# A change to a kernel

A Trainium2 kernel in Tile. Each change is traced through the code before it is run; then its result is given, and at the end why.

## The inputs

From the reference program:

~~~python
D_MODEL = 1024
BATCH = 1
SEQ = 256
DEPTH = 2
GRID_W = 64
Q_BLOCK = 128
HEAD_DIM = 64
ROPE_THETA = 10000.0
RMS_EPS = 1e-6
LN_EPS = 1e-5
A_HEADS = 4
A_KV_HEADS = 2
B_HEADS = 4
NA_WIN_H = 8
NA_WIN_W = 16
C_HEADS = 4
C_NOPE = 64
C_ROPE = 32
C_V = 64
C_Q_RANK = 192
C_KV_RANK = 128
D_CH = 256
CONV_W = 31
N_BRANCH = 4
MIX_W = 256
D_FF = 2816
N_EXPERTS = 8
TOP_K = 2
D_FF_EXPERT = 3584
ALPHA = (2 * DEPTH) ** 0.25
BETA = (8 * DEPTH) ** -0.25
D_IN = ((A_HEADS + 2 * A_KV_HEADS) * HEAD_DIM + 3 * B_HEADS * HEAD_DIM
        + C_Q_RANK + C_KV_RANK + C_ROPE + 2 * D_CH + N_BRANCH * D_MODEL)
kernel_name = 'hybrid_gated_encoder_block'
~~~

The reference program's inputs, by name, type and shape:

~~~text
x: float32 [1, 256, 1024]
ln_in_g: float32 [1024]
ln_in_b: float32 [1024]
w_in: float32 [2, 1024, 6240]
a_q_norm: float32 [2, 64]
a_k_norm: float32 [2, 64]
b_rpb: float32 [2, 4, 15, 31]
c_q_norm: float32 [2, 192]
c_kv_norm: float32 [2, 128]
c_w_uq: float32 [2, 192, 384]
c_w_ukv: float32 [2, 128, 512]
d_conv_w: float32 [2, 31, 1, 256]
d_conv_b: float32 [2, 256]
d_ln_g: float32 [2, 256]
d_ln_b: float32 [2, 256]
w_branch: float32 [2, 4, 256, 1024]
w_out: float32 [2, 1024, 1024]
ln_mix_g: float32 [2, 1024]
ln_mix_b: float32 [2, 1024]
ffn_w1: float32 [1, 1024, 2816]
ffn_w3: float32 [1, 1024, 2816]
ffn_w2: float32 [1, 2816, 1024]
moe_router: float32 [1, 1024, 8]
moe_w1: float32 [1, 8, 1024, 3584]
moe_w3: float32 [1, 8, 1024, 3584]
moe_w2: float32 [1, 8, 3584, 1024]
ln_ffn_g: float32 [2, 1024]
ln_ffn_b: float32 [2, 1024]
~~~

## The kernel

This version passes the check below. Parts that the changes do not touch are left out, as marked.

~~~python
import math
from contextlib import ExitStack
import numpy as np
import concourse.bass as bass
import concourse.tile as tile
from concourse import mybir
from concourse.bass import ds
from concourse.masks import make_identity
F32 = mybir.dt.float32
# ... lines 10 to 15 stand in the diff
PSUM = bass.MemoryType.PSUM
D = 1024
S = 256
DEPTH = 2
GRID_W = 64
FF = 2816
NE = 8
FFE = 3584
NU = 42
ALPHA = (2 * DEPTH) ** 0.25
LN_EPS = 1e-5
RMS_EPS = 1e-6
# ... lines 28 to 33 stand in the diff
    seq = []
    for l in range(DEPTH):
        for c, n in (("A", 2048), ("Bqk", 2048)):
            seq += [((c, l, u), n) for u in range(2)]
        seq.append((("Bv", l, 0), 2048))
        seq += [(("C", l, u), 1408) for u in range(2)]
        seq += [(("glu", l, u), 2048) for u in range(2)]
        for n in range(4):
            seq += [(("gate", l, n, h, u), 2048) for h in range(2) for u in range(2)]
            seq.append((("branch", l, n), 2048))
        seq += [(("out", l, h, u), 2048) for h in range(2) for u in range(2)]
        if l == 0:
            seq += [(("f1", j, u), 2048) for j in range(FF // 256) for u in range(2)]
            seq += [(("f2", j), 2048) for j in range(FF // 256)]
    place, off = {}, 0
    for k, n in seq:
        place[k] = (off, n)
        off += 128 * n
    return place, off
PLACE, PRE = _units()
def trunk(tc, A, out):
    nc = tc.nc
    ctx = ExitStack()
    pool = lambda name, **kw: ctx.enter_context(tc.tile_pool(name=name, **kw))
# ... lines 58 to 104 stand in the diff
    def mm3(ps, ah, al, bh, bl, start, stop):
        nc.tensor.matmul(ps, ah, bl, start=start, stop=False)
        nc.tensor.matmul(ps, al, bh, start=False, stop=False)
        nc.tensor.matmul(ps, ah, bh, start=False, stop=stop)
    def rsqrt(out, var, scale, eps):
        n = out.shape[-1]
        if scale is None:
            nc.vector.tensor_scalar(out, var, eps, None, op0=ALU.add)
        else:
            nc.vector.tensor_scalar(out, var, scale, eps, op0=ALU.mult, op1=ALU.add)
        nc.gpsimd.tensor_tensor(out, out, nhalf[:, :n], op=ALU.pow)
    def norm(xn, gb):
        st = small.tile([128, 2, 6], F32, name="st")
        for h in range(2):
            nc.vector.bn_stats(st[:, h], xn[:, h * 512:(h + 1) * 512])
        mv = small.tile([128, 2], F32, name="mv")
        nc.vector.bn_aggr(mv, st.rearrange("p a b -> p (a b)"))
        rs = small.tile([128, 1], F32, name="rs")
        rsqrt(rs, mv[:, 1:2], None, LN_EPS)
        for h in range(2):
            c = slice(h * 512, (h + 1) * 512)
            nc.vector.scalar_tensor_tensor(xn[:, c], xn[:, c], mv[:, 0:1], gb[:, 0, c],
# ... lines 127 to 173 stand in the diff
        b = [128, heads, n]
        nc.vector.tensor_tensor(tmp, src, cos[:, None, :].to_broadcast(b), op=ALU.mult)
        bh = [128, heads, h]
        nc.vector.tensor_tensor(dst[:, :, 0:h], src[:, :, h:n], sin[:, None, 0:h].to_broadcast(bh), op=ALU.mult)
        nc.vector.tensor_tensor(dst[:, :, h:n], src[:, :, 0:h], sin[:, None, h:n].to_broadcast(bh), op=ALU.mult)
        nc.vector.tensor_tensor(dst, dst, tmp, op=ALU.add)
    def attend(mp, heads, qk, v, scale, bias, yh, yl):
        for h in heads:
            q, k = qk(h)
            sc = sps.tile([128, 2, S], F32, name="s")
# ... lines 184 to 190 left out
            mx = small.tile([128, 2], F32, name="mx")
            nc.vector.tensor_reduce(mx, sc, axis=AX.X, op=ALU.max)
            nm = small.tile([128, 2], F32, name="nm")
            nc.vector.tensor_scalar(nm, mx, -m, None, op0=ALU.mult)
            sm = small.tile([128, 2], F32, name="sm")
            for t in range(2):
                nc.scalar.activation(p[:, t], sc[:, t], AF.Exp, scale=m, bias=nm[:, t:t + 1],
                                     accum_out=sm[:, t:t + 1])
            rc = small.tile([128, 2], F32, name="rc")
            nc.vector.reciprocal(rc, sm)
            for t in range(2):
                nc.vector.tensor_scalar(p[:, t], p[:, t], rc[:, t:t + 1], None, op0=ALU.mult)
            ptp = trp.tile([128, 2, S], F32, name="tr")
            for t in range(2):
                for kt in range(2):
                    nc.tensor.transpose(ptp[:, kt, t * 128:(t + 1) * 128], p[:, t, kt * 128:(kt + 1) * 128], ident)
            pt = mp.tile([128, 2, S], F32, name="pt", bufs=2)
            nc.scalar.activation(pt, ptp, AF.Copy)
            b = (h % 2) * 64
            yp = trp.tile([128, S], F32, name="tr")
# ... lines 211 to 226 stand in the diff
                nc.scalar.activation(vA[:, t], pa[t][:, 384:512], AF.Copy)
                ms = small.tile([128, 6], F32, name="ms")
                nc.vector.tensor_reduce(ms, sq.rearrange("p (h d) -> p h d", d=64), axis=AX.X, op=ALU.add)
                rsqrt(ms, ms, 1.0 / 64, RMS_EPS)
                xg = mp.tile([128, 384], F32, name="tk", bufs=3)
                nc.vector.tensor_tensor(xg, pa[t][:, 0:384], sm[:, SM_G:SM_G + 384], op=ALU.mult)
                xg = xg.rearrange("p (h d) -> p h d", d=64)
                tmp = sq.rearrange("p (h d) -> p h d", d=64)
                qk = mp.tile([128, 384], F32, name="tk", bufs=3)
                qk3 = qk.rearrange("p (h d) -> p h d", d=64)
                rope(qk3, xg, tmp, kc[:, K_CA + t * 64:K_CA + (t + 1) * 64],
                     kc[:, K_SA + t * 64:K_SA + (t + 1) * 64], 64)
                nc.vector.tensor_tensor(qk3, qk3, ms[:, :, None].to_broadcast([128, 6, 64]), op=ALU.mult)
                ps = trp.tile([128, 3, 128], F32, name="tr")
                for i in range(3):
# ... lines 242 to 252 stand in the diff
            lo64 = lambda h: slice((h // 2) * 64, (h // 2) * 64 + 64)
            attend(mp, range(4), lambda h: (qkA[lo64(h), h % 2], qkA[lo64(h), 2]),
# ... lines 255 to 261 stand in the diff
                nc.scalar.activation(ca[:, t], pc[t][:, :352], AF.Copy)
                sq = mp.tile([128, 384], F32, name="tk", bufs=3)
                rc = small.tile([128, 2], F32, name="rcc")
                nc.vector.scalar_tensor_tensor(sq[:, 0:192], ca[:, t, 0:192], 1.0 / 192, ca[:, t, 0:192],
                                               op0=ALU.mult, op1=ALU.mult, accum_out=rc[:, 0:1])
                nc.vector.scalar_tensor_tensor(sq[:, 192:320], ca[:, t, 192:320], 1.0 / 128, ca[:, t, 192:320],
                                               op0=ALU.mult, op1=ALU.mult, accum_out=rc[:, 1:2])
                rsqrt(rc, rc, None, RMS_EPS)
                nc.vector.tensor_scalar(ca[:, t, 0:192], ca[:, t, 0:192], rc[:, 0:1], None, op0=ALU.mult)
                nc.vector.tensor_scalar(ca[:, t, 192:320], ca[:, t, 192:320], rc[:, 1:2], None, op0=ALU.mult)
                ps = trp.tile([128, 3, 128], F32, name="tr")
# ... lines 273 to 275 left out
                tt = slice(t * 128, (t + 1) * 128)
# ... lines 277 to 282 left out
            for t in range(2):
                tt = slice(t * 128, (t + 1) * 128)
                cos = kc[:, K_CC + t * 32:K_CC + (t + 1) * 32]
                sin = kc[:, K_SC + t * 32:K_SC + (t + 1) * 32]
                pq = mm.tile([128, 512], F32, name="mm")
                nc.tensor.matmul(pq[:, :384], cT[:, 0, tt], cw[:, 0:384], start=True, stop=False)
                nc.tensor.matmul(pq[:, :384], cT[0:64, 1, tt], cw[0:64, 384:768], start=False, stop=True)
                pk = mm.tile([128, 512], F32, name="mm")
# ... lines 291 to 307 left out
                for dst, src in ((qC, qf), (kC, kf)):
                    ps = trp.tile([128, 4, 128], F32, name="tr")
                    for h in range(4):
                        nc.tensor.transpose(ps[0:96, h], src[:, h * 96:(h + 1) * 96], ident)
                    nc.scalar.activation(dst[:, :, tt], ps[0:96], AF.Copy)
            bt = {}
            def bias(h):
                b = mp.tile([128, 2, S], F32, name="bias", bufs=1)
                nc.sync.dma_start(b, A["biasB"][l, h])
                return b
            yB = yT()
# ... lines 319 to 325 stand in the diff
                sg = mp.tile([128, S], F32, name="sg", bufs=2)
                nc.scalar.activation(sg, pg[2 + c], AF.Sigmoid)
# ... lines 328 to 366 stand in the diff
                    nc.scalar.activation(g, g, AF.Sigmoid)
                    gate.append(g)
                if n == 1:
                    yC = yT()
                    attend(mp, range(4), lambda h: (qC[:, h], kC[:, h]),
# ... lines 372 to 379 stand in the diff
                            tt = slice(t * 128, (t + 1) * 128)
                            mm3(ps, yh[:, k, tt], yl[:, k, tt], wh[:, w], wl[:, w], k == 0, k == 1)
                        c = slice(h * 512, (h + 1) * 512)
                        if n == 0:
                            nc.vector.tensor_tensor(merged[:, t, c], ps, gate[h][:, t], op=ALU.mult)
# ... lines 385 to 405 stand in the diff
                    for i in range(2):
                        nc.tensor.transpose(tr[:, i, t * 128:(t + 1) * 128], s[:, i * 128:(i + 1) * 128], ident)
                a = fp.tile([128, 2, S], F32R, name="hh", bufs=nj)
                b = fp.tile([128, 2, S], F32R, name="hl", bufs=nj)
                hilo(a, b, tr)
# ... lines 411 to 536 stand in the diff
                            mm3(ps, xe[:, k, 0, s0:s0 + 128], xe[:, k, 1, s0:s0 + 128], wh[:, w], wl[:, w],
                                k == 0, k == 7)
                    s = swiglu(ep, ps)
# ... lines 540 to 597 stand in the diff
def _constants():
    def table(rot):
        t = np.arange(S)
        nf = rot // 4
        inv = (np.float32(10000.0) ** (-np.arange(nf, dtype=np.float32) / np.float32(nf))).astype(np.float32)
        row = (t // GRID_W).astype(np.float32)
        col = (t % GRID_W).astype(np.float32)
        ang = np.concatenate([row[:, None] * inv, col[:, None] * inv], axis=-1).astype(np.float32)
        return np.cos(ang).astype(np.float32), np.sin(ang).astype(np.float32)
    kc = np.zeros((128, K_N), np.float32)
    for rot, c0, s0 in ((64, K_CA, K_SA), (32, K_CC, K_SC)):
# ... lines 609 to 615 left out
def _layout(inp):
    w_in, w_br, w_out = (np.asarray(inp[k]) for k in ("w_in", "w_branch", "w_out"))
    f1, f3, f2 = (np.asarray(inp[k])[0] for k in ("ffn_w1", "ffn_w3", "ffn_w2"))
# ... lines 619 to 624 left out
    for key, (off, n) in PLACE.items():
        kind = key[0]
        if kind in ("A", "Bqk", "C", "glu"):
            _, l, u = key
# ... lines 629 to 637 left out
        elif kind == "gate":
            _, l, b, h, u = key
# ... lines 640 to 643 left out
        elif kind == "out":
            _, l, h, u = key
            blk = w_out[l, u * 512:(u + 1) * 512, h * 512:(h + 1) * 512]
        elif kind == "f1":
            _, j, u = key
# ... lines 649 to 655 left out
    nj = FFE // 256
    wmoe = np.empty((NE, NU, 128, 2048), np.float32)
# ... lines 658 to 661 left out
    sm = np.zeros((DEPTH, 128, SM_N), np.float32)
# ... lines 663 to 695 left out
    bias = np.full((DEPTH, 4, S, S), -1.0e30, np.float32)
# ... lines 697 to 699 left out
    lnp = np.stack([np.stack([np.asarray(inp[n + "_g"])[l] if l is not None else np.asarray(inp[n + "_g"]),
# ... lines 701 to 718 left out
~~~

## The check

Each version is built for the chip and then run in the instruction-level simulator with its race detector on. The run must end, and the outputs must be finite and agree with the reference within bounds. A version can fail by a data race, a semaphore race, a deadlock, NaN or inf, wrong values, a read of memory that it has not written, or a refusal by the build. The simulator fills memory that was never written with NaN and refuses most reads of bytes that still belong to an earlier tile. Tile gives a tile its slot at its first write; tiles of one tag take their slots in the order in which the code first writes them, while other ready work may be reordered; a deadlock over slots is found when the kernel is built.

## Change 1, to the kernel above

~~~diff
--- before.py
+++ after.py
@@ -10,6 +10,7 @@
 F32R = mybir.dt.float32r
 BF16 = mybir.dt.bfloat16
 I32 = mybir.dt.int32
+U32 = mybir.dt.uint32
 AF = mybir.ActivationFunctionType
 ALU = mybir.AluOpType
 AX = mybir.AxisListType
@@ -28,6 +29,8 @@
 CONV = 31
 PAD = CONV // 2
 CAP = 128
+NR2 = 6
+LAG = 2
 SM_G, SM_CQ, SM_CKV, SM_CW, SM_CB, SM_LG, SM_LB, SM_N = 0, 384, 386, 387, 449, 451, 453, 455
 K_CA, K_SA, K_CC, K_SC, K_IO, K_N = 0, 128, 256, 320, 384, 512
 def _units():
@@ -58,47 +61,52 @@
     cst = pool("cst", bufs=1)
     rawp = pool("raw", bufs=4)
     wp = pool("w", bufs=3)
-    xp = pool("x", bufs=4)
-    xtp = pool("xt", bufs=1)
+    xp = pool("x", bufs=2)
     lnp = pool("ln", bufs=1)
-    small = pool("small", bufs=4)
+    small = pool("small", bufs=2)
     mm = pool("mm", bufs=4, space=PSUM)
     sps = pool("sps", bufs=2, space=PSUM)
     trp = pool("trp", bufs=2, space=PSUM)
     def f(ap):
         return ap.bitcast(F32)
-    gb_t = {}
     def load_gb(i):
         g = lnp.tile([128, 2, D], F32, name="gb")
         src = A["lnp"]
         nc.sync.dma_start(g.rearrange("p a d -> p (a d)"),
                           bass.AP(tensor=src.tensor, offset=src.offset + i * 2 * D,
                                   ap=[[0, 128], [1, 2 * D]]))
-        gb_t[i] = g
-    x_in = []
+        return g
+    x_in = xp.tile([128, 2, D], F32, name="x")
     for t in range(2):
-        xt = xp.tile([128, D], F32, name="x")
-        nc.sync.dma_start(xt, A["x"][t * 128:(t + 1) * 128, :])
-        x_in.append(xt)
-    load_gb(0)
+        nc.sync.dma_start(x_in[:, t], A["x"][t * 128:(t + 1) * 128, :])
+    gb0 = load_gb(0)
     kc = cst.tile([128, K_N], F32, name="kc")
     nc.sync.dma_start(kc, A["kc"])
     ident = cst.tile([128, 128], F32, name="ident")
     make_identity(nc, ident)
+    xh = cst.tile([128, 2, 8, 128], F32R, name="xh")
+    xl = cst.tile([128, 2, 8, 128], F32R, name="xl")
     nhalf = cst.tile([128, 16], F32, name="nhalf")
     nc.vector.memset(nhalf, -0.5)
-    def split(src, n=2048, cols=None):
-        raw = rawp.tile([128, 2048], F32, name="raw")
+    def fetch(src, pool=None, tag="raw", bufs=None, n=2048):
+        raw = (pool or rawp).tile([128, 2048], F32, name="raw", tag=tag, **({"bufs": bufs} if bufs else {}))
         nc.sync.dma_start(raw[:, :n], src)
+        return raw
+    def split(raw, n=2048, parts=2):
         wh = wp.tile([128, 2048], F32R, name="wh")
         wl = wp.tile([128, 2048], F32R, name="wl")
-        nc.scalar.activation(wh[:, :n], raw[:, :n], AF.Copy)
-        nc.vector.tensor_tensor(wl[:, :n], raw[:, :n], f(wh[:, :n]), op=ALU.subtract)
+        for i in range(parts):
+            c = slice(i * n // parts, (i + 1) * n // parts)
+            hilo(wh[:, c], wl[:, c], raw[:, c])
         return wh, wl
+    later = []
     def unit(*key):
+        for _ in range(5):
+            if later:
+                later.pop(0)()
         off, n = PLACE[key]
         src = A["wpre"]
-        return split(bass.AP(tensor=src.tensor, offset=src.offset + off, ap=[[n, 128], [1, n]]), n)
+        return split(fetch(bass.AP(tensor=src.tensor, offset=src.offset + off, ap=[[n, 128], [1, n]]), n=n), n)
     def hilo(hi, lo, src):
         nc.scalar.activation(hi, src, AF.Copy)
         nc.vector.tensor_tensor(lo, src, f(hi), op=ALU.subtract)
@@ -127,47 +135,71 @@
                                            op0=ALU.subtract, op1=ALU.mult)
             nc.vector.scalar_tensor_tensor(xn[:, c], xn[:, c], rs, gb[:, 1, c],
                                            op0=ALU.mult, op1=ALU.add)
-    def residual_norm(x, ps, gb):
-        xn = xp.tile([128, D], F32, name="x")
+    def norm_sums(xn, gb, sums):
+        nm = small.tile([128, 2], F32, name="nmean")
+        nc.vector.tensor_scalar(nm[:, 0:1], sums[:, 0:1], sums[:, 1:2], -1.0 / D, op0=ALU.add, op1=ALU.mult)
+        nc.vector.tensor_scalar(nm[:, 1:2], nm[:, 0:1], 1.0 / 32, None, op0=ALU.mult)
+        vs = small.tile([128, 2], F32, name="vs")
+        rs = small.tile([128, 1], F32, name="rs")
+        half = [slice(h * 512, (h + 1) * 512) for h in range(2)]
+        for h in range(2):
+            sq = sps.tile([128, 512], F32, name="s")
+            nc.scalar.activation(sq, xn[:, half[h]], AF.Square, scale=1.0 / 32, bias=nm[:, 1:2],
+                                 accum_out=vs[:, h:h + 1])
+        for h in range(2):
+            nc.vector.scalar_tensor_tensor(xn[:, half[h]], xn[:, half[h]], nm[:, 0:1], gb[:, 0, half[h]],
+                                           op0=ALU.add, op1=ALU.mult)
+        nc.vector.tensor_scalar(rs, vs[:, 0:1], vs[:, 1:2], LN_EPS, op0=ALU.add, op1=ALU.add)
+        nc.gpsimd.tensor_tensor(rs, rs, nhalf[:, 0:1], op=ALU.pow)
+        for h in range(2):
+            nc.vector.scalar_tensor_tensor(xn[:, half[h]], xn[:, half[h]], rs, gb[:, 1, half[h]],
+                                           op0=ALU.mult, op1=ALU.add)
+            yield half[h]
+    xn_t = [None]
+    def residual_norm(t, x, ps, gb):
+        if t == 0:
+            xn_t[0] = xp.tile([128, 2, D], F32, name="x")
+        xn = xn_t[0][:, t]
         for h in range(2):
             c = slice(h * 512, (h + 1) * 512)
             nc.vector.scalar_tensor_tensor(xn[:, c], x[:, c], ALPHA, ps[h], op0=ALU.mult, op1=ALU.add)
         norm(xn, gb)
         return xn
-    def transposed(src):
-        hi = xtp.tile([128, 8, S], F32R, name="xh")
-        lo = xtp.tile([128, 8, S], F32R, name="xl")
-        for t in range(2):
-            for j in range(2):
-                ps = trp.tile([128, 4, 128], F32, name="tr")
-                for i in range(4):
-                    k = 4 * j + i
-                    nc.tensor.transpose(ps[:, i], src[t][:, k * 128:(k + 1) * 128], ident)
-                c = slice(t * 128, (t + 1) * 128)
-                hilo(hi[:, 4 * j:4 * j + 4, c], lo[:, 4 * j:4 * j + 4, c], ps)
-        return hi, lo
-    def gemm_tok(xh, xl, keys, n):
+    def transposed(t, src):
+        for j in range(2):
+            ps = trp.tile([128, 4, 128], F32, name="tr")
+            for i in range(4):
+                k = 4 * j + i
+                nc.tensor.transpose(ps[:, i], src[:, k * 128:(k + 1) * 128], ident)
+            hilo(xh[:, t, 4 * j:4 * j + 4], xl[:, t, 4 * j:4 * j + 4], ps)
+    def gemm_tok(keys, n, by_tile=False):
         ps = [mm.tile([128, 512], F32, name="mm") for _ in range(2)]
         per = 8 // len(keys)
+        todo = []
         for u, key in enumerate(keys):
-            wh, wl = unit(*key)
-            for t in range(2):
-                c = slice(t * 128, (t + 1) * 128)
-                for i in range(per):
-                    k = u * per + i
-                    w = slice(i * n, (i + 1) * n)
-                    mm3(ps[t][:, :n], xh[:, k, c], xl[:, k, c], wh[:, w], wl[:, w], k == 0, k == 7)
+            w = unit(*key)
+            todo += [(t, u, w) for t in range(2)]
+            if not by_tile:
+                part(todo, ps, per, n)
+                todo = []
+        part(sorted(todo, key=lambda a: a[0]), ps, per, n)
         return ps
-    def gemm_feat(xh, xl, keys):
-        ps = [mm.tile([128, 512], F32, name="mm") for _ in range(4)]
+    def part(todo, ps, per, n):
+        for t, u, (wh, wl) in todo:
+            for i in range(per):
+                k = u * per + i
+                w = slice(i * n, (i + 1) * n)
+                mm3(ps[t][:, :n], xh[:, t, k], xl[:, t, k], wh[:, w], wl[:, w], k == 0, k == 7)
+    def gemm_feat(keys):
+        ps = [mm.tile([128, 2, 128], F32, name="mm") for _ in range(4)]
         for u, key in enumerate(keys):
             wh, wl = unit(*key)
             for b in range(4):
                 for i in range(4):
                     k = u * 4 + i
                     w = slice(i * 512 + b * 128, i * 512 + (b + 1) * 128)
-                    mm3(ps[b][:, :S], wh[:, w], wl[:, w], xh[:, k], xl[:, k], k == 0, k == 7)
-        return [p[:, :S] for p in ps]
+                    mm3(ps[b], wh[:, w], wl[:, w], xh[:, :, k], xl[:, :, k], k == 0, k == 7)
+        return [p.rearrange("p t c -> p (t c)") for p in ps]
     def rope(dst, src, tmp, cos, sin, n):
         h = n // 2
         heads = src.shape[1]
@@ -211,16 +243,20 @@
             for kt in range(2):
                 nc.tensor.matmul(yp[b:b + 64], v(h, kt), pt[:, kt], start=kt == 0, stop=kt == 1)
             hilo(yh[b:b + 64, h // 2], yl[b:b + 64, h // 2], yp[b:b + 64])
-    def mixer(l, x, gb):
+    def mixer(l, xs, gb):
+        x = []
         with tc.tile_pool(name=f"mix{l}", bufs=1, reuse_waits="tile") as mp:
             sm = mp.tile([128, SM_N], F32, name="smc")
             nc.sync.dma_start(sm, A["sm"][l])
-            xh, xl = transposed(x)
+            for t in range(2):
+                x.append(xs(t))
+                transposed(t, x[t])
+            gt = gb()
             yT = lambda: (mp.tile([128, 2, S], F32R, name="yh", bufs=3),
                           mp.tile([128, 2, S], F32R, name="yl", bufs=3))
             qkA = mp.tile([128, 3, S], F32, name="qkA")
             vA = mp.tile([128, 2, 128], F32, name="vA")
-            pa = gemm_tok(xh, xl, [("A", l, 0), ("A", l, 1)], 512)
+            pa = gemm_tok([("A", l, 0), ("A", l, 1)], 512)
             for t in range(2):
                 sq = mp.tile([128, 384], F32, name="tk", bufs=3)
                 nc.scalar.activation(sq, pa[t][:, 0:384], AF.Square)
@@ -242,11 +278,11 @@
                     nc.tensor.transpose(ps[:, i], qk[:, i * 128:(i + 1) * 128], ident)
                 nc.scalar.activation(qkA[:, :, t * 128:(t + 1) * 128], ps, AF.Copy)
             qkB = mp.tile([128, 4, S], F32, name="qkB")
-            pb = gemm_feat(xh, xl, [("Bqk", l, 0), ("Bqk", l, 1)])
+            pb = gemm_feat([("Bqk", l, 0), ("Bqk", l, 1)])
             for b in range(4):
                 nc.scalar.activation(qkB[:, b], pb[b], AF.Copy)
             vB = mp.tile([128, 2, S], F32, name="vB")
-            pv = gemm_tok(xh, xl, [("Bv", l, 0)], 256)
+            pv = gemm_tok([("Bv", l, 0)], 256)
             for t in range(2):
                 nc.scalar.activation(vB[:, t], pv[t][:, :S], AF.Copy)
             yA = yT()
@@ -255,7 +291,7 @@
                    lambda h, kt: vA[:, kt, lo64(h)], 0.125, None, *yA)
             cw = mp.tile([128, 1280], F32, name="cw")
             nc.sync.dma_start(cw, A["cw"][l])
-            pc = gemm_tok(xh, xl, [("C", l, 0), ("C", l, 1)], 352)
+            pc = gemm_tok([("C", l, 0), ("C", l, 1)], 352)
             ca = mp.tile([128, 2, 352], F32, name="ca", tag="ca")
             cT = mp.tile([128, 3, S], F32, name="cT")
             for t in range(2):
@@ -319,7 +355,7 @@
             hb = lambda h: slice((h % 2) * 64, (h % 2) * 64 + 64)
             attend(mp, range(4), lambda h: (qkB[hb(h), h // 2], qkB[hb(h), 2 + h // 2]),
                    lambda h, kt: vB[:, kt, h * 64:(h + 1) * 64], 0.125, bias, *yB)
-            pg = gemm_feat(xh, xl, [("glu", l, 0), ("glu", l, 1)])
+            pg = gemm_feat([("glu", l, 0), ("glu", l, 1)])
             ud = mp.tile([128, 2, S + 2 * PAD], F32, name="ud")
             nc.vector.memset(ud, 0.0)
             for c in range(2):
@@ -328,39 +364,42 @@
                 nc.vector.tensor_tensor(ud[:, c, PAD:PAD + S], pg[c], sg, op=ALU.mult)
             ac = mp.tile([128, 2, S], F32, name="ac", tag="ca")
             for c in range(2):
-                w = lambda k: sm[:, SM_CW + c * CONV + k:SM_CW + c * CONV + k + 1]
-                nc.vector.tensor_scalar(ac[:, c], ud[:, c, 0:S], w(0), sm[:, SM_CB + c:SM_CB + c + 1],
-                                        op0=ALU.mult, op1=ALU.add)
+                w = lambda k, c=c: sm[:, SM_CW + c * CONV + k:SM_CW + c * CONV + k + 1]
+                later.append(lambda c=c, w=w: nc.vector.tensor_scalar(
+                    ac[:, c], ud[:, c, 0:S], w(0), sm[:, SM_CB + c:SM_CB + c + 1], op0=ALU.mult, op1=ALU.add))
                 for k in range(1, CONV):
-                    nc.vector.scalar_tensor_tensor(ac[:, c], ud[:, c, k:k + S], w(k), ac[:, c],
-                                                   op0=ALU.mult, op1=ALU.add)
-            yD = yT()
-            dn = mp.tile([128, 2, S], F32, name="dn", tag="ud")
-            for t in range(2):
-                ps = trp.tile([128, S], F32, name="tr")
-                for c in range(2):
-                    nc.tensor.transpose(ps[:, c * 128:(c + 1) * 128], ac[:, c, t * 128:(t + 1) * 128], ident)
-                st = small.tile([128, 2, 6], F32, name="st")
-                nc.vector.bn_stats(st[:, 0], ps)
-                mv = small.tile([128, 2], F32, name="mv")
-                nc.vector.bn_aggr(mv, st[:, 0])
-                rs = small.tile([128, 1], F32, name="rs")
-                rsqrt(rs, mv[:, 1:2], None, LN_EPS)
-                nc.vector.tensor_scalar(dn[:, t], ps, mv[:, 0:1], rs, op0=ALU.subtract, op1=ALU.mult)
-            for c in range(2):
-                ps = trp.tile([128, S], F32, name="tr")
-                for t in range(2):
-                    nc.tensor.transpose(ps[:, t * 128:(t + 1) * 128], dn[:, t, c * 128:(c + 1) * 128], ident)
-                yd = mp.tile([128, S], F32, name="sg", bufs=2)
-                nc.scalar.activation(yd, ps, AF.Silu, scale=sm[:, SM_LG + c:SM_LG + c + 1],
-                                     bias=sm[:, SM_LB + c:SM_LB + c + 1])
-                hilo(yD[0][:, c], yD[1][:, c], yd)
-            yC = None
+                    later.append(lambda c=c, k=k, w=w: nc.vector.scalar_tensor_tensor(
+                        ac[:, c], ud[:, c, k:k + S], w(k), ac[:, c], op0=ALU.mult, op1=ALU.add))
+            yC = yD = None
             merged = mp.tile([128, 2, D], F32, name="merged")
             for n in range(4):
+                if n == 3:
+                    while later:
+                        later.pop(0)()
+                    yD = yT()
+                    dn = mp.tile([128, 2, S], F32, name="dn", tag="ud")
+                    for t in range(2):
+                        ps = trp.tile([128, S], F32, name="tr")
+                        for c in range(2):
+                            nc.tensor.transpose(ps[:, c * 128:(c + 1) * 128], ac[:, c, t * 128:(t + 1) * 128], ident)
+                        st = small.tile([128, 2, 6], F32, name="st")
+                        nc.vector.bn_stats(st[:, 0], ps)
+                        mv = small.tile([128, 2], F32, name="mv")
+                        nc.vector.bn_aggr(mv, st[:, 0])
+                        rs = small.tile([128, 1], F32, name="rs")
+                        rsqrt(rs, mv[:, 1:2], None, LN_EPS)
+                        nc.vector.tensor_scalar(dn[:, t], ps, mv[:, 0:1], rs, op0=ALU.subtract, op1=ALU.mult)
+                    for c in range(2):
+                        ps = trp.tile([128, S], F32, name="tr")
+                        for t in range(2):
+                            nc.tensor.transpose(ps[:, t * 128:(t + 1) * 128], dn[:, t, c * 128:(c + 1) * 128], ident)
+                        yd = mp.tile([128, S], F32, name="sg", bufs=2)
+                        nc.scalar.activation(yd, ps, AF.Silu, scale=sm[:, SM_LG + c:SM_LG + c + 1],
+                                             bias=sm[:, SM_LB + c:SM_LB + c + 1])
+                        hilo(yD[0][:, c], yD[1][:, c], yd)
                 gate = []
                 for h in range(2):
-                    pg = gemm_tok(xh, xl, [("gate", l, n, h, 0), ("gate", l, n, h, 1)], 512)
+                    pg = gemm_tok([("gate", l, n, h, 0), ("gate", l, n, h, 1)], 512)
                     g = mp.tile([128, 2, 512], F32, name="gate", bufs=3)
                     for t in range(2):
                         nc.scalar.activation(g[:, t], pg[t], AF.Copy)
@@ -372,8 +411,8 @@
                            lambda h, kt: vC[:, kt, h * 64:(h + 1) * 64], 96 ** -0.5, None, *yC)
                 yh, yl = (yA, yB, yC, yD)[n]
                 wh, wl = unit("branch", l, n)
-                for h in range(2):
-                    for t in range(2):
+                for t in range(2):
+                    for h in range(2):
                         ps = mm.tile([128, 512], F32, name="mm")
                         for k in range(2):
                             w = slice(k * D + h * 512, k * D + (h + 1) * 512)
@@ -385,21 +424,26 @@
                         else:
                             nc.vector.tensor_tensor(gate[h][:, t], ps, gate[h][:, t], op=ALU.mult)
                             nc.vector.tensor_tensor(merged[:, t, c], merged[:, t, c], gate[h][:, t], op=ALU.add)
-            mh, ml = transposed([merged[:, 0], merged[:, 1]])
-            po = [gemm_tok(mh, ml, [("out", l, h, 0), ("out", l, h, 1)], 512) for h in range(2)]
-            return [residual_norm(x[t], [po[0][t], po[1][t]], gb) for t in range(2)]
+                    if n == 3:
+                        transposed(t, merged[:, t])
+            po = [gemm_tok([("out", l, h, 0), ("out", l, h, 1)], 512, by_tile=h == 1) for h in range(2)]
+            return lambda t: residual_norm(t, x[t], [po[0][t], po[1][t]], gt)
     def swiglu(fp, ps):
         s = fp.tile([128, 256], F32, name="fs", bufs=2)
         nc.scalar.activation(s, ps[:, 0:256], AF.Silu)
         nc.vector.tensor_tensor(s, ps[:, 256:512], s, op=ALU.mult)
         return s
-    def ffn(x, gb):
+    def ffn(xs, gb):
         with tc.tile_pool(name="ffn", bufs=1, reuse_waits="tile") as fp:
-            xh, xl = transposed(x)
+            x = []
+            for t in range(2):
+                x.append(xs(t))
+                transposed(t, x[t])
+            gt = gb()
             nj = FF // 256
             hh, hl = [], []
             for j in range(nj):
-                ps = gemm_tok(xh, xl, [("f1", j, 0), ("f1", j, 1)], 512)
+                ps = gemm_tok([("f1", j, 0), ("f1", j, 1)], 512)
                 tr = trp.tile([128, 2, S], F32, name="tr")
                 for t in range(2):
                     s = swiglu(fp, ps[t])
@@ -411,126 +455,134 @@
                 hh.append(a)
                 hl.append(b)
             po = [[mm.tile([128, 512], F32, name="mm") for _ in range(2)] for _ in range(2)]
-            for j in range(nj):
-                wh, wl = unit("f2", j)
+            def second(j, t, wh, wl):
+                tt = slice(t * 128, (t + 1) * 128)
+                for h in range(2):
+                    for k in range(2):
+                        w = slice(k * D + h * 512, k * D + (h + 1) * 512)
+                        mm3(po[t][h], hh[j][:, k, tt], hl[j][:, k, tt], wh[:, w], wl[:, w],
+                            j == 0 and k == 0, j == nj - 1 and k == 1)
+            for j in range(nj - 2):
+                w = unit("f2", j)
                 for t in range(2):
-                    tt = slice(t * 128, (t + 1) * 128)
-                    for h in range(2):
-                        for k in range(2):
-                            w = slice(k * D + h * 512, k * D + (h + 1) * 512)
-                            mm3(po[t][h], hh[j][:, k, tt], hl[j][:, k, tt], wh[:, w], wl[:, w],
-                                j == 0 and k == 0, j == nj - 1 and k == 1)
-            return [residual_norm(x[t], po[t], gb) for t in range(2)]
-    def moe(x, gb):
+                    second(j, t, *w)
+            ws = [(j, unit("f2", j)) for j in (nj - 2, nj - 1)]
+            for t in range(2):
+                for j, w in ws:
+                    second(j, t, *w)
+            return lambda t: residual_norm(t, x[t], po[t], gt)
+    def moe(xs, gb):
         with tc.tile_pool(name="moe", bufs=1, reuse_waits="tile") as ep:
+            nj = FFE // 256
+            src = A["wmoe"]
+            ready = {}
+            order = []
+            for j in range(nj + LAG):
+                order += [2 * j, 2 * j + 1] * (j < nj) + [28 + j - LAG] * (j >= LAG)
+            count = [0]
+            places = [(rawp, "raw", None)] * 4 + [(ep, "raw2", NR2)] * NR2 + [(lnp, "gb", None), (xp, "x", None)]
+            def prefetch(i, p, tag, n):
+                ready[0, order[i]] = fetch(src[0, order[i]], p, tag, n)
+            def block(e, i, inner):
+                if inner:
+                    raw = fetch(src[e, i], ep, "raw2", NR2)
+                elif (e, i) in ready:
+                    raw = ready.pop((e, i))
+                else:
+                    n = len(places) - 2
+                    raw = fetch(src[e, i], *places[count[0] % n])
+                    count[0] += 1
+                return split(raw, parts=2 if e == NE - 1 and i in order[-2:] else 1)
             iota = kc[:, K_IO:K_IO + 128]
             rt = ep.tile([128, 8, NE], F32, name="rt")
             nc.sync.dma_start(rt, A["router"])
-            lg = ep.tile([128, 2, NE], F32, name="lg")
-            xT = ep.tile([128, 8, S], F32, name="rxT")
-            for t in range(2):
-                tt = slice(t * 128, (t + 1) * 128)
+            tri = ep.tile([128, 2, 128], BF16, name="tri")
+            nc.vector.memset(tri, 1.0)
+            nc.gpsimd.affine_select(tri[:, 0], tri[:, 0], pattern=[[1, 128]], compare_op=ALU.is_gt, fill=0.0,
+                                    base=0, channel_multiplier=-1)
+            xT = ep.tile([128, 2, 8, 128], F32, name="rxT", tag="xe")
+            sh = [128, 2, NE]
+            pos = ep.tile(sh, F32, name="pos")
+            selb = ep.tile(sh, BF16, name="selb")
+            top = ep.tile(sh, F32, name="top")
+            idx = ep.tile([128, 2, 8], U32, name="idx")
+            oh2 = ep.tile([128, 2, 2, NE], F32, name="oh2")
+            pp = sps.tile([128, 2, NE], F32, name="s")
+            x = []
+            for t in range(2):
+                x.append(xs(t))
+                lps = sps.tile([NE, 128], F32, name="s")
                 for j in range(2):
                     ps = trp.tile([128, 4, 128], F32, name="tr")
                     for i in range(4):
                         k = 4 * j + i
                         nc.tensor.transpose(ps[:, i], x[t][:, k * 128:(k + 1) * 128], ident)
-                    nc.vector.tensor_copy(xT[:, 4 * j:4 * j + 4, tt], ps)
-                ps = sps.tile([128, NE], F32, name="s")
-                for k in range(8):
-                    nc.tensor.matmul(ps, xT[:, k, tt], rt[:, k], start=k == 0, stop=k == 7)
-                nc.vector.tensor_copy(lg[:, t], ps)
-            sh = [128, 2, NE]
-            io8 = ep.tile(sh, F32, name="io8")
-            nc.vector.tensor_scalar(io8, iota[:, None, 0:NE].to_broadcast(sh), float(NE), None, op0=ALU.subtract)
-            oh, mx = [], []
-            cur = lg
-            for r in range(2):
-                m = ep.tile([128, 2], F32, name=f"rm{r}")
-                nc.vector.tensor_reduce(m, cur, axis=AX.X, op=ALU.max)
-                c = ep.tile(sh, F32, name="rcd")
-                nc.vector.tensor_tensor(c, cur, m[:, :, None].to_broadcast(sh), op=ALU.is_equal)
-                nc.vector.tensor_tensor(c, c, io8, op=ALU.mult)
-                i = ep.tile([128, 2], F32, name="ri")
-                nc.vector.tensor_reduce(i, c, axis=AX.X, op=ALU.min)
-                o = ep.tile(sh, F32, name=f"oh{r}")
-                nc.vector.tensor_tensor(o, io8, i[:, :, None].to_broadcast(sh), op=ALU.is_equal)
-                if r == 0:
-                    nx = ep.tile(sh, F32, name="lg2")
-                    nc.vector.scalar_tensor_tensor(nx, o, -3.0e38, cur, op0=ALU.mult, op1=ALU.add)
-                    cur = nx
-                oh.append(o)
-                mx.append(m)
-            sel = ep.tile(sh, F32, name="sel")
-            nc.vector.tensor_tensor(sel, oh[0], oh[1], op=ALU.add)
-            selb = ep.tile(sh, BF16, name="selb")
-            nc.vector.tensor_copy(selb, sel)
-            tri = ep.tile([128, 2, 128], BF16, name="tri")
-            nc.vector.memset(tri, 1.0)
-            nc.gpsimd.affine_select(tri[:, 0], tri[:, 0], pattern=[[1, 128]], compare_op=ALU.is_gt, fill=0.0,
-                                    base=0, channel_multiplier=-1)
-            pp = sps.tile([128, 3, NE], F32, name="s")
-            nc.tensor.matmul(pp[:, 0], tri[:, 0], selb[:, 0], start=True, stop=True)
-            nc.tensor.matmul(pp[:, 1], tri[:, 1], selb[:, 0], start=True, stop=False)
-            nc.tensor.matmul(pp[:, 1], tri[:, 0], selb[:, 1], start=False, stop=True)
-            nc.tensor.matmul(pp[:, 2], tri[:, 1], selb[:, 0], start=True, stop=False)
-            nc.tensor.matmul(pp[:, 2], tri[:, 1], selb[:, 1], start=False, stop=True)
-            pos = ep.tile(sh, F32, name="pos")
-            nc.vector.scalar_tensor_tensor(pos, pp[:, 0:2], 1.0, sel, op0=ALU.add, op1=ALU.mult)
-            nc.vector.tensor_scalar(pos, pos, 1.0, None, op0=ALU.subtract)
-            most = ep.tile([128, 1], F32, name="most")
-            nc.vector.tensor_reduce(most, pp[:, 2], axis=AX.X, op=ALU.max)
-            mosti = ep.tile([128, 1], I32, name="mosti")
-            nc.vector.tensor_copy(mosti, most)
-            over = nc.values_load(mosti[0:1, 0:1], min_val=0, max_val=S)
+                    nc.vector.tensor_copy(xT[:, t, 4 * j:4 * j + 4], ps)
+                    for k in range(4 * j, 4 * j + 4):
+                        nc.tensor.matmul(lps, rt[:, k], xT[:, t, k], start=k == 0, stop=k == 7)
+                lgT = ep.tile([NE, 128], F32, name="lgT", tag="fs", bufs=2)
+                nc.vector.tensor_copy(lgT, lps)
+                lp = trp.tile([128, NE], F32, name="tr")
+                nc.tensor.transpose(lp, lgT, ident[0:NE, 0:NE])
+                lg = ep.tile([128, NE], F32, name="lg", bufs=2)
+                nc.vector.tensor_copy(lg, lp)
+                nc.vector.max(top[:, t], lg)
+                nc.vector.max_index(idx[:, t], top[:, t], lg)
+                sel = ep.tile([128, NE], F32, name="sel", bufs=2)
+                nc.vector.tensor_tensor(oh2[:, t], iota[:, None, 0:NE].to_broadcast([128, 2, NE]),
+                                        idx[:, t, 0:2, None].to_broadcast([128, 2, NE]), op=ALU.is_equal)
+                nc.vector.tensor_tensor(selb[:, t], oh2[:, t, 0], oh2[:, t, 1], op=ALU.add)
+                if t:
+                    nc.tensor.matmul(pp[:, 1], tri[:, 1], selb[:, 0], start=True, stop=False)
+                nc.tensor.matmul(pp[:, t], tri[:, 0], selb[:, t], start=t == 0, stop=True)
+                nc.vector.tensor_tensor(sel, oh2[:, t, 0], oh2[:, t, 1], op=ALU.add)
+                nc.vector.scalar_tensor_tensor(pos[:, t], pp[:, t], 1.0, sel, op0=ALU.add, op1=ALU.mult)
+                nc.vector.tensor_scalar(pos[:, t], pos[:, t], 1.0, None, op0=ALU.subtract)
+                hilo(xh[:, t].rearrange("p k c -> p (k c)"), xl[:, t].rearrange("p k c -> p (k c)"), x[t])
+            for i in range(2):
+                prefetch(5 + NR2 + i, *places[4 + NR2 + i])
             gate = ep.tile(sh, F32, name="egate")
             w2 = ep.tile([128, 2], F32, name="rw2")
             w1 = ep.tile([128, 2], F32, name="rw1")
-            nc.vector.tensor_tensor(w2, mx[1], mx[0], op=ALU.subtract)
-            nc.scalar.activation(w2, w2, AF.Exp)
-            nc.vector.tensor_scalar(w1, w2, 1.0, None, op0=ALU.add)
-            nc.vector.reciprocal(w1, w1)
-            nc.vector.tensor_tensor(w2, w2, w1, op=ALU.mult)
-            for t in range(2):
-                nc.vector.tensor_scalar(gate[:, t], oh[0][:, t], w1[:, t:t + 1], None, op0=ALU.mult)
-                nc.vector.scalar_tensor_tensor(gate[:, t], oh[1][:, t], w2[:, t:t + 1], gate[:, t],
-                                               op0=ALU.mult, op1=ALU.add)
-            xh = xtp.tile([128, 2, D], F32R, name="xh")
-            xl = xtp.tile([128, 2, D], F32R, name="xl")
-            acc = []
-            for t in range(2):
-                hilo(xh[:, t], xl[:, t], x[t])
-                a = xp.tile([128, D], F32, name="x")
-                nc.scalar.mul(a, x[t], ALPHA)
-                acc.append(a)
+            acc = x
+            sums = ep.tile([128, 2, 2], F32, name="sums")
+            def weights(*_):
+                nc.vector.tensor_tensor(w2, top[:, :, 1], top[:, :, 0], op=ALU.subtract)
+                nc.scalar.activation(w2, w2, AF.Exp)
+                nc.vector.tensor_scalar(w1, w2, 1.0, None, op0=ALU.add)
+                nc.vector.reciprocal(w1, w1)
+                nc.vector.tensor_tensor(w2, w2, w1, op=ALU.mult)
+                for t in range(2):
+                    nc.vector.tensor_scalar(gate[:, t], oh2[:, t, 0], w1[:, t:t + 1], None, op0=ALU.mult)
+                    nc.vector.scalar_tensor_tensor(gate[:, t], oh2[:, t, 1], w2[:, t:t + 1], gate[:, t],
+                                                   op0=ALU.mult, op1=ALU.add)
+                    nc.scalar.mul(x[t], x[t], ALPHA)
             def gather(e, ne, off):
                 n = 128 * ne
-                oh = ep.tile([128, 2, 256], F32R, name="ohe", bufs=2)
+                oh = ep.tile([128, 2, 256], F32R, name="ohe")
                 for t in range(2):
                     for i in range(ne):
                         nc.vector.tensor_scalar(oh[:, t, i * 128:(i + 1) * 128], iota, float(off),
                                                 pos[:, t, e + i:e + i + 1], op0=ALU.add, op1=ALU.is_equal)
                 xe = ep.tile([128, 8, 2, 256], F32R, name="xe")
                 for k in range(8):
-                    ps = sps.tile([128, 2, 256], F32, name="s")
-                    for b, src in enumerate((xh, xl)):
+                    ps = mm.tile([128, 2, 256], F32, name="mm")
+                    for b, a in enumerate((xh, xl)):
                         for t in range(2):
-                            nc.tensor.matmul(ps[:, b, :n], src[:, t, k * 128:(k + 1) * 128], oh[:, t, :n],
+                            nc.tensor.matmul(ps[:, b, :n], a[:, t, k], oh[:, t, :n],
                                              start=t == 0, stop=t == 1)
                     if k % 2:
                         nc.scalar.activation(xe[:, k, :, :n], ps[:, :, :n], AF.Copy)
                     else:
                         nc.vector.tensor_copy(xe[:, k, :, :n], ps[:, :, :n])
                 return oh, xe
-            nj = FFE // 256
-            src = A["wmoe"]
-            def expert(e, oh, xe, s0):
-                moe_unit = lambda i: split(src[e, i])
-                hp = []
-                for j in range(nj):
+            def expert(e, oh, xe, s0, before=None, following=None, inner=False):
+                ohT = ep.tile([128, 2, 128], F32R, name="ohT")
+                py = [sps.tile([128, 512], F32, name="s") for _ in range(2)]
+                def first(j):
                     ps = mm.tile([128, 512], F32, name="mm")
                     for u in range(2):
-                        wh, wl = moe_unit(2 * j + u)
+                        wh, wl = block(e, 2 * j + u, inner)
                         for i in range(4):
                             k = 4 * u + i
                             w = slice(i * 512, (i + 1) * 512)
@@ -540,58 +592,82 @@
                     tr = trp.tile([128, 2, 128], F32, name="tr")
                     for i in range(2):
                         nc.tensor.transpose(tr[:, i], s[:, i * 128:(i + 1) * 128], ident)
-                    h = ep.tile([128, 2, 2, 128], F32R, name="eh", bufs=nj + 2)
+                    h = ep.tile([128, 2, 2, 128], F32R, name="eh", bufs=3)
                     hilo(h[:, 0], h[:, 1], tr)
-                    hp.append(h)
-                ohT = ep.tile([128, 2, 128], F32R, name="ohT", bufs=2)
-                tr = trp.tile([128, 2, 128], F32, name="tr")
-                for t in range(2):
-                    nc.tensor.transpose(tr[:, t], f(oh[:, t, s0:s0 + 128]), ident)
-                nc.scalar.activation(ohT, tr, AF.Copy)
-                py = [sps.tile([128, 512], F32, name="s") for _ in range(2)]
+                    return h
+                def second(j, h):
+                    wh, wl = block(e, 28 + j, inner)
+                    for half in range(2):
+                        for k in range(2):
+                            w = slice(k * D + half * 512, k * D + (half + 1) * 512)
+                            mm3(py[half], h[:, 0, k], h[:, 1, k], wh[:, w], wl[:, w],
+                                j == 0 and k == 0, j == nj - 1 and k == 1)
+                hs = []
                 for j in range(nj):
-                    wh, wl = moe_unit(28 + j)
-                    for h in range(2):
-                        for k in range(2):
-                            w = slice(k * D + h * 512, k * D + (h + 1) * 512)
-                            mm3(py[h], hp[j][:, 0, k], hp[j][:, 1, k], wh[:, w], wl[:, w],
-                                j == 0 and k == 0, j == nj - 1 and k == 1)
-                yh = ep.tile([128, D], F32R, name="eyh")
-                yl = ep.tile([128, D], F32R, name="eyl")
+                    if j == 1 and before:
+                        before()
+                    hs.append(first(j))
+                    if j == 2:
+                        tr = trp.tile([128, 2, 128], F32, name="tr")
+                        for t in range(2):
+                            nc.tensor.transpose(tr[:, t], f(oh[:, t, s0:s0 + 128]), ident)
+                        nc.scalar.activation(ohT, tr, AF.Copy)
+                    if j >= LAG:
+                        second(j - LAG, hs[j - LAG])
+                if following:
+                    following()
+                for j in range(nj - LAG, nj):
+                    second(j, hs[j])
+                y = ep.tile([128, 2, D], F32R, name="ey", tag="raw2" if inner else "ey", bufs=NR2 if inner else None)
                 for h in range(2):
                     c = slice(h * 512, (h + 1) * 512)
-                    hilo(yh[:, c], yl[:, c], py[h])
-                for t in range(2):
-                    for h in range(2):
-                        c = slice(h * 512, (h + 1) * 512)
-                        ps = mm.tile([128, 512], F32, name="mm")
-                        nc.tensor.matmul(ps, ohT[:, t], yl[:, c], start=True, stop=False)
-                        nc.tensor.matmul(ps, ohT[:, t], yh[:, c], start=False, stop=True)
-                        nc.vector.scalar_tensor_tensor(acc[t][:, c], ps, gate[:, t, e:e + 1], acc[t][:, c],
-                                                       op0=ALU.mult, op1=ALU.add)
-            for e in range(0, NE, 2):
-                if e == 4:
-                    with tc.If(over > CAP):
-                        for g in range(0, NE, 2):
-                            oh, xe = gather(g, 2, CAP)
-                            for i in range(2):
-                                expert(g + i, oh, xe, i * 128)
-                oh, xe = gather(e, 2, 0)
-                for i in range(2):
-                    expert(e + i, oh, xe, i * 128)
-            for t in range(2):
-                norm(acc[t], gb)
-            return acc
-    for t in range(2):
-        norm(x_in[t], gb_t[0])
-    x = x_in
+                    hilo(y[:, 0, c], y[:, 1, c], py[h])
+                def add(*ts):
+                    for t in ts or range(2):
+                        for h in range(2):
+                            c = slice(h * 512, (h + 1) * 512)
+                            ps = mm.tile([128, 512], F32, name="mm")
+                            nc.tensor.matmul(ps, ohT[:, t], y[:, 1, c], start=True, stop=False)
+                            nc.tensor.matmul(ps, ohT[:, t], y[:, 0, c], start=False, stop=True)
+                            nc.vector.scalar_tensor_tensor(acc[t][:, c], ps, gate[:, t, e:e + 1], acc[t][:, c],
+                                                           op0=ALU.mult, op1=ALU.add,
+                                                           accum_out=sums[:, t, h:h + 1])
+                return add
+            cur = [gather(0, 2, 0)]
+            add = weights
+            for e in range(NE):
+                nxt = None
+                if e % 2 and e + 1 < NE:
+                    nxt = lambda e=e: cur.append(gather(e + 1, 2, 0))
+                if e == NE - 1:
+                    gt = gb()
+                add = expert(e, *cur[e // 2], (e % 2) * 128, add, nxt)
+            add()
+            pc = sps.tile([128, NE], F32, name="s")
+            for t in range(2):
+                nc.tensor.matmul(pc, tri[:, 1], selb[:, t], start=t == 0, stop=t == 1)
+            most = ep.tile([128, 1], F32, name="most")
+            nc.vector.tensor_reduce(most, pc, axis=AX.X, op=ALU.max)
+            mosti = ep.tile([128, 1], I32, name="mosti")
+            nc.vector.tensor_copy(mosti, most)
+            over = nc.values_load(mosti[0:1, 0:1], min_val=0, max_val=S)
+            with tc.If(over > CAP):
+                for g in range(0, NE, 2):
+                    oh, xe = gather(g, 2, CAP)
+                    for i in range(2):
+                        expert(g + i, oh, xe, i * 128, inner=True)()
+            for t in range(2):
+                for c in norm_sums(acc[t], gt, sums[:, t]):
+                    nc.sync.dma_start(out[t * 128:(t + 1) * 128, c], acc[t][:, c])
+    def first(t):
+        norm(x_in[:, t], gb0)
+        return x_in[:, t]
+    xs = first
     for l in range(DEPTH):
-        load_gb(1 + 2 * l)
-        x = mixer(l, x, gb_t[1 + 2 * l])
-        load_gb(2 + 2 * l)
-        x = ffn(x, gb_t[2]) if l % 2 == 0 else moe(x, gb_t[4])
-    for t in range(2):
-        nc.sync.dma_start(out[t * 128:(t + 1) * 128, :], x[t])
+        xs = mixer(l, xs, lambda l=l: load_gb(1 + 2 * l))
+        if l % 2 == 0:
+            xs = ffn(xs, lambda: load_gb(2))
+    moe(xs, lambda: load_gb(4))
     ctx.close()
 def _halves(n):
     return np.concatenate([np.arange(0, n, 2), np.arange(1, n, 2)])
~~~

### Trace

1. The hunks, in order.
- Constants: `U32`, `NR2 = 6`, `LAG = 2`.
- Pools: `xp` 4 → 2 bufs with `[128, 2, D]` tiles; `xtp` removed; `small` 4 → 2; `xh`, `xl` become single `cst` tiles; `fetch` and `split` separate; `later` queue drained five at a time in `unit`.
- `norm_sums` is new; `residual_norm` runs per `t`; `transposed` writes the shared `xh`/`xl`; `gemm_tok` gains `by_tile`; `gemm_feat` uses `[128, 2, 128]` outputs.
- `mixer` takes lazy `xs`, `gb`; call sites drop arguments.
- The convolution is deferred; the `yD` block moves to `n == 3`.
- The branch loop becomes t-outer; `transposed(t, merged[:, t])` at `n == 3`.
- `ffn`: lazy input, last two `f2` units by tile.
- `moe`: new router with `max`/`max_index`, prefetch into tags `gb` and `x`, interleaved `first`/`second`, deferred `add`, `If` moved to the end, `acc = x`.

2. Tag `x`, 2 slots. `x_in` is read last by `residual_norm` of mixer 0, which writes xn1: two live. xn2 takes the slot of `x_in`. xn3 takes that of xn1, whose last read, in the ffn residual, comes earlier. In `moe`, x is xn3 and the other slot is free after the residuals of mixer 1. Two slots are enough.

3. Tag `gb`, 1 slot. `gt = gb()` stands after both `xs(t)` calls, which hold the last reads of the previous `gb`. The release needs nothing that waits on the new load.

4. Tag `mm`, 4 slots. `po` holds all four until the lazy residuals. Between them `transposed` uses `trp`, and the router uses `sps` and `trp`. The next `mm` tile follows both residuals, so no cycle forms.

5. Tags `wh`/`wl`, 3 slots. `by_tile` holds two units at once, and so does `ws`. Two is below three. Accumulation flags: in `part` sorted by t, each `ps[t]` runs k = 0..7 in order in its own tile. In `second`, `stop` comes at j = 10, k = 1, and `ws` keeps j = 9 before 10.

6. Shared `xh`/`xl`. At `n == 3` both `gemm_tok` gate calls precede `transposed(t, merged[:, t])`; no later reader needs the old x. `merged[:, t]` is complete after h = 1 because t is now outer. In `moe`, `xh[:, t]` flattened holds token-major x, and `a[:, t, k]` is columns k·128.., as `gather` needs.

7. The `later` queue holds 2·31 = 62 items. Units for n = 0..2 number 15, giving 75 pops, so the queue empties; the `while later` covers any rest. FIFO order keeps k = 0 first, and `c`, `k`, `w` are bound by defaults. `ac` shares tag `ca`; the printed readers of `ca` precede it. `dn` takes tag `ud` after the last tap.

8. `yT`, 3 slots. The order is now yA, yB, yC (n = 1), yD (n = 3). yA is released after the branch of n = 0, before yD is written. This closes.

9. `small` at 2 bufs. In `attend` each name has one live tile per head; `norm` and `norm_sums` have one `rs` each per call. No third live tile appears.

10. Tag `s`, 2 slots, in the router. `pp` is first written at the end of t = 0, after `lps` of t = 0 was read by `tensor_copy(lgT, lps)`. During t = 1, `pp` and the second `lps` are live: two. `py` takes both after `pos[:, 1]` is computed. `gather` has moved to `mm`, so `following()` does not compete with `py`. The next expert's `py` waits for `hilo(y..., py[h])`, which is earlier in the code.

11. Flags on `pp`. t = 0: `start=True, stop=True` into `pp[:, 0]`, read at once by `pos`. t = 1: `start=True` into `pp[:, 1]`, then `start=False` adds. The Trainium skill, PSUM — Partial Sum Buffer, states that the second start clears bits and not data; the group of `pp[:, 0]` is closed by then. `pp[:, 1]` is count(tile 0) plus the prefix of tile 1, as before.

12. Prefetch indices. `order` starts 0,1,2,3 (j = 0,1), then 4,5,28, 6,7,29, 8,9,30. `places` has 4 + 6 + 2 = 12 entries. i = 0: `prefetch(11, *places[10])` fetches `order[11]` = 9 into tag `gb`. i = 1: `order[12]` = 30 into tag `x`. Both are popped by `block` for expert 0, at `first(4)` and `second(2)`. The `gb` slot frees then, well before `gt = gb()` at e = 7. Other blocks cycle `places[count % 10]`.

13. Tag `xe`. `xT` is 2·8·128·4 = 8 KiB under the tag of `xe` (16 KiB, one slot), last read by the router matmuls before `gather(0)`. For odd e, `following()` comes after `first(13)`, the last reader of `xe`; `oh` (now one slot) was last read at j = 2.

14. `ohT`, `ey`, one slot each. The previous `add` runs at j = 1, and the new `ohT` is written at j = 2. The new `y` is written at the end. `eh` with 3 bufs: at j = 2, h0, h1, h2 are live and `second(0)` frees h0 before h3 is written.

15. `acc = x`. `weights` scales `x[t]` at e = 0, j = 1, after the router and `hilo` read it, and before the first `add` at e = 1. `sums` is written by every `add`; the last one covers every token, since unselected tokens add 0. If `accum_out` sums the written output, as the printed use for `rc` does with `op1=ALU.mult`, `sums` is the row sum per half. In `norm_sums`, Square((x − mean)/32) sums to Σ(x − mean)²/1024, the variance for D = 1024.

16. New operands. `max` over 8 columns gives 8 sorted values, and `top[:, :, 1] − top[:, :, 0]` matches the old `mx[1] − mx[0]`. `is_equal` takes fp32 `iota` and U32 `idx`; the Trainium skill, VectorE: DVE Perf Modes, states that integer operands are converted to fp32. `sq` is an fp32 ScalarE write to PSUM, a 4-byte dtype. `lp` transposes `[8, 128]` with `ident[0:8, 0:8]`.

17. The `If` body. Inner fetches use only `raw2`; `y` takes one of its six slots until `add()`, which follows at once. Tags `wh`, `wl`, `mm`, `s`, `tr`, `xe`, `ohe`, `ohT`, `eh` have no live tile from outside, as `add()` and the read of `pc` precede it. `gt` and `acc` use other tags.

18. SBUF in `moe`, KiB. Lasting pools: `xh`/`xl` 16, `kc` 2, `ident` 0.5, raw 32, w 48, x 16, gb 8, about 123 with `small`. `ep`: raw2 48, xe 16, ey 8, eh 6, ohe 2, fs 2, ohT 1, tri 0.5, small tiles about 1: 84.5. The total is near 207.5, against about 208 usable. In bytes: lasting 16384 + 2048 + 512 + 64 + 32768 + 49152 + 16384 + 8192 = 125504; `small` 2·(64 + 11·32) = 832; `ep` large 85504; `rt` 256, pos/top/idx/egate 256, selb 32, oh2 128, lg and sel 128, five at 32 = 160, sum 960. Total 212800, against about 208 KiB: a margin of at most 192 bytes. Lines 184–190 and others are left out, and the `mix1` pool closes before `ep` is filled. The mixer shrinks in `small` and keeps x at 16 KiB.

19. No certain fault was found. The largest risk is the space total of step 18, which fits by 192 bytes on the printed tiles, so a refusal is possible. The riskiest new access is the prefetch into tag `gb`, closed by `ready.pop((e, i))` at expert 0, ahead of `gt = gb()`. The forecast is a pass.

Verdict before the run: it passes the check (chance of passing: 62 in 100).

### Result

The version passed the check.

## Why change 1 passed

A near version deadlocked:

~~~text
DeadlockException: Deadlock detected!
Tile ohe_7358 (needed by I-7359, InstTensorScalarPtr from kernel.py::565) is waiting for a slot of tag 'ohe' (without tag= or offset=, a tile's tag is its name) of pool 'moe' (bufs=1); all of that tag's slots are held by ohe_5506.
Tile raw_5799 (needed by I-5800, InstDMACopy from kernel.py::93) is waiting for a slot of tag 'gb' of pool 'ln' (bufs=1); all of that tag's slots are held by raw_5498.
Tile raw_5859 (needed by I-5860, InstDMACopy from kernel.py::93) is waiting for a slot of tag 'x' of pool 'x' (bufs=2); all of that tag's slots are held by raw_5500, x_5392.
[cut]
~~~

From that version to this one:

~~~diff
--- before.py
+++ after.py
@@ -490,5 +490,5 @@
                     raw = ready.pop((e, i))
                 else:
-                    n = len(places) - 2 if e == NE - 1 else len(places)
+                    n = len(places) - 2
                     raw = fetch(src[e, i], *places[count[0] % n])
                     count[0] += 1
@@ -652,5 +652,5 @@
             nc.vector.tensor_copy(mosti, most)
             over = nc.values_load(mosti[0:1, 0:1], min_val=0, max_val=S)
-            if 0:
+            with tc.If(over > CAP):
                 for g in range(0, NE, 2):
                     oh, xe = gather(g, 2, CAP)
~~~

The tightest place is the pair of prefetches. `prefetch(5 + NR2 + i, *places[4 + NR2 + i])` puts `order[11]` = 9 into the single `gb` slot and `order[12]` = 30 into the free `x` slot. Each slot stays taken until `split` reads it. `n = len(places) - 2` = 10 keeps every other fetch on `raw` and `raw2`.

The near version used `len(places)` = 12 for `e < NE - 1`. Expert 0 fetches blocks 0, 1, 2, 3, 4, 5, 28, 6, 7, 29 at counts 0 to 9. Block 8, at count 10, went to `gb`, which block 9 held. The other differing line, `if 0:`, only left out the `If` body, which stands after all of these fetches.

The deciding rule comes from the check: tiles of one tag are first written in code order. Block 9's `wh` follows block 8's `wh`, which needs block 8's fetch, which needs the slot that only block 9's `split` frees.

The message fits: `raw_5799` (block 8, the next fetch onto `gb` in code order) waits on `gb`, held by `raw_5498` (block 9, the prefetch). The other waits are likely downstream. `raw_5859` (likely block 10, count 11) waits on `x`, held by `raw_5500` (likely block 30, split after block 9) and `x_5392`. `ohe_7358` needs expert 1 to read `ohe_5506`. That deadlock gives no program. This version on a chip: not run.

The trace in hindsight. Step 12 decided it: blocks 9 and 30, and `places[count % 10]`, are right. Step 19 credits only `ready.pop((e, i))`, which the deadlocked version also has; the closing line is `n = len(places) - 2`.

Step 18 is false in "2·(64 + 11·32) = 832". The printed `small` names besides `st` number ten, giving 768, a total of 212736 and a margin of at most 256 bytes. Step 19 repeats the false figure in "fits by 192 bytes".

The result settles that SBUF fits, and that the `accum_out` row sum assumed in step 15 agrees with the reference in the simulator. Steps 7, 9 and 18 rested partly on left-out lines. No run shows whether the `If` body of step 17 was entered.

To carry over. When a prefetch parks a tile in a tag with one free slot, list which fetches can land on that tag between the prefetch and its consumer, running the rotation counter by hand. A fetch that lands there and is consumed earlier in code order, through a shared tag such as `wh`, closes a slot cycle.
